# Sample rows of the value projection split over two halves of the contraction in one PSUM bank, with the sum and the hand-back on other engines

A Trainium2 kernel in raw Bass, reviewed for correctness before it was run.

## The reference

~~~python
import math
import jax, jax.numpy as jnp
from jax import lax
import numpy as np
D_MODEL = 1024
BATCH = 1
SEQ = 512
DEPTH = 1
DEC_BATCH = 8
DEC_SEQ = 8
PAST_LEN = 2048
PAGE_SIZE = 128
M_HEADS = 4
M_HEAD_DIM = 128
M_WIDTH = M_HEADS * M_HEAD_DIM
M_CHUNK = 64
CONV_WIDTH = 4
QK_WIDTH = 2 * M_WIDTH
A_HEADS = 4
A_HEAD_DIM = 128
A_GROUP_WIDTH = A_HEADS * A_HEAD_DIM
WINDOWS = (128, 512, 2048)
DILATIONS = (1, 4, 16)
N_GROUPS = 3
A_OUT_WIDTH = A_GROUP_WIDTH
IN_SPLITS = (QK_WIDTH, M_WIDTH, M_WIDTH, M_HEADS, M_HEADS) + (A_GROUP_WIDTH,) * (3 * N_GROUPS) + (D_MODEL, D_MODEL)
D_IN = sum(IN_SPLITS)
P_HEADS = 8
P_QDIM = 256
P_HALF = P_QDIM // 2
P_NKEYS = 128
P_EXPERTS = P_NKEYS * P_NKEYS
P_TOPK = 16
P_TOKEN_BLOCK = 256
RMS_EPS = 1e-6
kernel_name = 'hybrid_mlstm_dilated_attn_peer_step'
def _rmsnorm(x, g):
    x32 = x.astype(jnp.float32)
    y = x32 * lax.rsqrt(jnp.mean(x32 * x32, axis=-1, keepdims=True) + RMS_EPS)
    return (y * g.astype(jnp.float32)).astype(x.dtype)
def _softmax_lse(s):
    m = jnp.max(s, axis=-1, keepdims=True)
    e = jnp.exp(s - m)
    l = jnp.sum(e, axis=-1, keepdims=True)
    return e / l, (m + jnp.log(l))[..., 0]
def _causal_conv(u, state, w, b):
    L = u.shape[1]
    uu = jnp.concatenate([state.astype(u.dtype), u], axis=1)
    out = b + w[0] * uu[:, 0:L]
    for j in range(1, CONV_WIDTH):
        out = out + w[j] * uu[:, j:j + L]
    return out, uu[:, L:]
def _mlstm_chunkwise(q, k, v, ipre, logf, C0, n0, m0):
    B, H, L, _ = q.shape
    lc = math.gcd(L, M_CHUNK)
    nc = L // lc
    def chunks(t):
        return jnp.moveaxis(t.reshape(t.shape[:2] + (nc, lc) + t.shape[3:]), 2, 0)
    causal = jnp.tril(jnp.ones((lc, lc), dtype=bool))
    def step(carry, inp):
        C, n, m = carry
        qc, kc, vc, ic, fc = inp
        b = jnp.cumsum(fc, axis=-1)
        dmat = b[..., :, None] - b[..., None, :] + ic[..., None, :]
        dmat = jnp.where(causal, dmat, -jnp.inf)
        inter = b + m[..., None]
        mt = jnp.maximum(inter, jnp.max(dmat, axis=-1))
        w_in = jnp.exp(dmat - mt[..., None])
        w_prev = jnp.exp(inter - mt)
        s = jnp.einsum('bhtd,bhsd->bhts', qc, kc) * w_in
        num = jnp.einsum('bhts,bhsv->bhtv', s, vc) + w_prev[..., None] * jnp.einsum('bhtk,bhkv->bhtv', qc, C)
        den = jnp.sum(s, axis=-1) + w_prev * jnp.einsum('bhtk,bhk->bht', qc, n)
        h = num / jnp.maximum(jnp.abs(den), jnp.exp(-mt))[..., None]
        m_new = mt[..., -1]
        w_end = jnp.exp(b[..., -1:] - b + ic - m_new[..., None])
        decay = jnp.exp(b[..., -1] + m - m_new)
        C_new = decay[..., None, None] * C + jnp.einsum('bhs,bhsk,bhsv->bhkv', w_end, kc, vc)
        n_new = decay[..., None] * n + jnp.einsum('bhs,bhsk->bhk', w_end, kc)
        return (C_new, n_new, m_new), h
    (C, n, m), hs = lax.scan(step, (C0, n0, m0),
                             (chunks(q), chunks(k), chunks(v), chunks(ipre), chunks(logf)))
    h = jnp.moveaxis(hs, 0, 2).reshape(B, H, L, v.shape[-1])
    return h, C, n, m
def _band_dilated_attn(q, k, v, window, dil):
    B, S, H, hd = q.shape
    nw = window // dil
    ls = S // dil
    blk = min(nw, ls)
    nb = -(-ls // blk)
    lp = nb * blk
    def sub(t, front):
        t = t.astype(jnp.float32).reshape(B, ls, dil, H, hd)
        return jnp.pad(t, ((0, 0), (front, lp - ls), (0, 0), (0, 0), (0, 0)))
    qs = sub(q, 0).reshape(B, nb, blk, dil, H, hd)
    ks = sub(k, blk).reshape(B, nb + 1, blk, dil, H, hd)
    vs = sub(v, blk).reshape(B, nb + 1, blk, dil, H, hd)
    kb = jnp.concatenate([ks[:, :-1], ks[:, 1:]], axis=2)
    vb = jnp.concatenate([vs[:, :-1], vs[:, 1:]], axis=2)
    s = jnp.einsum('bnqrhd,bnkrhd->bnrhqk', qs, kb) * (hd ** -0.5)
    qi = jnp.arange(blk)[:, None] + blk
    ki = jnp.arange(2 * blk)[None, :]
    dist = qi - ki
    kpos = jnp.arange(nb)[:, None, None] * blk + ki[None] - blk
    mask = (dist >= 0) & (dist <= nw) & (kpos >= 0)
    s = jnp.where(mask[None, :, None, None], s, -jnp.inf)
    p, lse = _softmax_lse(s)
    o = jnp.einsum('bnrhqk,bnkrhd->bnqrhd', p, vb)
    o = o.reshape(B, lp, dil, H, hd)[:, :ls].reshape(B, S, H, hd)
    lse = lse.transpose(0, 1, 4, 2, 3).reshape(B, lp, dil, H)[:, :ls].reshape(B, S, H)
    return o, lse
def _gathered_dilated_attn(q, k, v, buf, window, dil):
    T = q.shape[1]
    Wb = buf.shape[1]
    nw = window // dil
    ek = jnp.concatenate([buf[:, :, 0].astype(k.dtype), k], axis=1)
    ev = jnp.concatenate([buf[:, :, 1].astype(v.dtype), v], axis=1)
    idx = Wb + jnp.arange(T)[:, None] - dil * jnp.arange(nw + 1)[None, :]
    valid = idx >= 0
    idx = jnp.maximum(idx, 0)
    kg = ek[:, idx].astype(jnp.float32)
    vg = ev[:, idx].astype(jnp.float32)
    s = jnp.einsum('bthd,btjhd->bthj', q.astype(jnp.float32), kg) * (q.shape[-1] ** -0.5)
    s = jnp.where(valid[None, :, None, :], s, -jnp.inf)
    p, lse = _softmax_lse(s)
    o = jnp.einsum('bthj,btjhd->bthd', p, vg)
    new_buf = jnp.stack([ek[:, -Wb:], ev[:, -Wb:]], axis=2)
    return o, lse, new_buf
def _peer(h, wq, k1, k2, u, v):
    T = h.shape[0]
    blk = math.gcd(T, P_TOKEN_BLOCK)
    def one_block(hb):
        q = (hb @ wq).reshape(blk, P_HEADS, P_QDIM).astype(jnp.float32)
        s1 = jnp.einsum('thd,nd->thn', q[..., :P_HALF], k1.astype(jnp.float32))
        s2 = jnp.einsum('thd,nd->thn', q[..., P_HALF:], k2.astype(jnp.float32))
        v1, i1 = lax.top_k(s1, P_TOPK)
        v2, i2 = lax.top_k(s2, P_TOPK)
        cand = (v1[..., :, None] + v2[..., None, :]).reshape(blk, P_HEADS, P_TOPK * P_TOPK)
        cidx = (i1[..., :, None] * P_NKEYS + i2[..., None, :]).reshape(blk, P_HEADS, P_TOPK * P_TOPK)
        sc, pos = lax.top_k(cand, P_TOPK)
        eidx = jnp.take_along_axis(cidx, pos, axis=-1)
        g = jax.nn.softmax(sc, axis=-1)
        act = jax.nn.gelu(jnp.einsum('td,thkd->thk', hb, u[eidx]).astype(jnp.float32), approximate=False)
        return jnp.einsum('thk,thkd->td', (g * act).astype(hb.dtype), v[eidx])
    out = lax.map(one_block, h.reshape(T // blk, blk, h.shape[-1]))
    return out.reshape(T, h.shape[-1])
def _layer(x, c, state, prm):
    B, L, _ = x.shape
    dt = x.dtype
    f32 = jnp.float32
    prompt = state is None
    if prompt:
        bufs = (None,) * N_GROUPS
        C0 = jnp.zeros((B, M_HEADS, M_HEAD_DIM, M_HEAD_DIM), f32)
        n0 = jnp.zeros((B, M_HEADS, M_HEAD_DIM), f32)
        m0 = jnp.zeros((B, M_HEADS), f32)
        conv_s = jnp.zeros((B, CONV_WIDTH - 1, QK_WIDTH), dt)
    else:
        bufs = state[:N_GROUPS]
        C0 = state[3].astype(f32)
        n0 = state[4].astype(f32)
        m0 = state[5].astype(f32)
        conv_s = state[6]
    mod = (jax.nn.silu(c) @ prm['w_ada'] + prm['b_ada'])[:, None, :]
    sh1, sc1, ga1, sh2, sc2, ga2 = jnp.split(mod, 6, axis=-1)
    h = _rmsnorm(x, prm['g_pre1']) * (1 + sc1) + sh1
    split_points = np.cumsum(IN_SPLITS)[:-1].tolist()
    parts = jnp.split(h @ prm['w_in'], split_points, axis=-1)
    qk, conv_new = _causal_conv(parts[0], conv_s, prm['conv_w'], prm['conv_b'])
    qk = jax.nn.silu(qk)
    def heads(t):
        return t.reshape(B, L, M_HEADS, M_HEAD_DIM).transpose(0, 2, 1, 3).astype(f32)
    qm = heads(qk[..., :M_WIDTH])
    km = heads(qk[..., M_WIDTH:]) * (M_HEAD_DIM ** -0.5)
    vm = heads(parts[1])
    ipre = (parts[3] + prm['b_igate']).astype(f32).transpose(0, 2, 1)
    logf = jax.nn.log_sigmoid((parts[4] + prm['b_fgate']).astype(f32)).transpose(0, 2, 1)
    hm, C1, n1, m1 = _mlstm_chunkwise(qm, km, vm, ipre, logf, C0, n0, m0)
    hm = hm.transpose(0, 2, 1, 3) * jax.nn.sigmoid(parts[2].astype(f32)).reshape(B, L, M_HEADS, M_HEAD_DIM)
    hm = hm * lax.rsqrt(jnp.mean(hm * hm, axis=-1, keepdims=True) + RMS_EPS)
    hm = (hm.reshape(B, L, M_WIDTH) * prm['mh_norm_g'].astype(f32)).astype(dt)
    branch_a = hm @ prm['w_a']
    outs, lses, new_bufs = [], [], []
    for g in range(N_GROUPS):
        qa, ka, va = (t.reshape(B, L, A_HEADS, A_HEAD_DIM) for t in parts[5 + 3 * g:8 + 3 * g])
        if prompt:
            o, lse = _band_dilated_attn(qa, ka, va, WINDOWS[g], DILATIONS[g])
            keep = min(WINDOWS[g], L)
            nbuf = jnp.stack([ka[:, L - keep:], va[:, L - keep:]], axis=2)
        else:
            o, lse, nbuf = _gathered_dilated_attn(qa, ka, va, bufs[g], WINDOWS[g], DILATIONS[g])
        outs.append(o)
        lses.append(lse)
        new_bufs.append(nbuf)
    wgt = jax.nn.softmax(jnp.stack(lses), axis=0)
    oa = jnp.einsum('gblh,gblhd->blhd', wgt, jnp.stack(outs)).reshape(B, L, A_OUT_WIDTH).astype(dt)
    branch_b = oa @ prm['w_b']
    merged = jax.nn.sigmoid(parts[14]) * branch_a + jax.nn.sigmoid(parts[15]) * branch_b
    x = x + ga1 * _rmsnorm(merged @ prm['w_out'], prm['g_post1'])
    h2 = _rmsnorm(x, prm['g_pre2']) * (1 + sc2) + sh2
    f = _peer(h2.reshape(B * L, D_MODEL), prm['peer_wq'], prm['peer_k1'], prm['peer_k2'],
              prm['peer_u'], prm['peer_v']).reshape(B, L, D_MODEL)
    x = x + ga2 * _rmsnorm(f, prm['g_post2'])
    return x, (new_bufs[0], new_bufs[1], new_bufs[2], C1, n1, m1, conv_new)
def setup_inputs(seed: int = 0) -> dict:
    key = jax.random.key(seed)
    ks = jax.random.split(key, 40)
    f32 = jnp.float32
    def nrm(k, shape, scale):
        return jax.random.normal(k, shape, f32) * scale
    def gain(k, shape):
        return 1.0 + 0.02 * jax.random.normal(k, shape, f32)
    D = D_MODEL
    inp = {}
    inp['x_prompt'] = nrm(ks[0], (BATCH, SEQ, D), 1.0)
    inp['x_sample'] = nrm(ks[1], (DEC_BATCH, DEC_SEQ, D), 1.0)
    for g in range(N_GROUPS):
        inp['cache_win%d_kv' % g] = nrm(ks[2 + g], (DEPTH, DEC_BATCH, min(WINDOWS[g], PAST_LEN), 2, A_HEADS, A_HEAD_DIM), 1.0)
    inp['state_mlstm_C'] = nrm(ks[5], (DEPTH, DEC_BATCH, M_HEADS, M_HEAD_DIM, M_HEAD_DIM), 0.1)
    inp['state_mlstm_n'] = nrm(ks[6], (DEPTH, DEC_BATCH, M_HEADS, M_HEAD_DIM), 0.5)
    inp['state_mlstm_m'] = jax.random.uniform(ks[7], (DEPTH, DEC_BATCH, M_HEADS), f32, 0.0, 2.0)
    inp['state_conv'] = nrm(ks[8], (DEPTH, DEC_BATCH, CONV_WIDTH - 1, QK_WIDTH), 1.0)
    inp['c_prompt'] = nrm(ks[9], (BATCH, D), 1.0)
    inp['c_sample'] = nrm(ks[10], (DEC_BATCH, D), 1.0)
    inp['w_ada'] = nrm(ks[11], (DEPTH, D, 6 * D), 0.5 * D ** -0.5)
    inp['b_ada'] = nrm(ks[12], (DEPTH, 6 * D), 0.02)
    inp['g_pre1'] = gain(ks[13], (DEPTH, D))
    inp['g_post1'] = gain(ks[14], (DEPTH, D))
    inp['g_pre2'] = gain(ks[15], (DEPTH, D))
    inp['g_post2'] = gain(ks[16], (DEPTH, D))
    inp['w_in'] = nrm(ks[17], (DEPTH, D, D_IN), D ** -0.5)
    inp['conv_w'] = nrm(ks[18], (DEPTH, CONV_WIDTH, QK_WIDTH), CONV_WIDTH ** -0.5)
    inp['conv_b'] = nrm(ks[19], (DEPTH, QK_WIDTH), 0.02)
    inp['b_igate'] = nrm(ks[20], (DEPTH, M_HEADS), 0.1)
    inp['b_fgate'] = jnp.linspace(3.0, 6.0, M_HEADS, dtype=f32)[None] + nrm(ks[21], (DEPTH, M_HEADS), 0.1)
    inp['mh_norm_g'] = gain(ks[22], (DEPTH, M_WIDTH))
    inp['w_a'] = nrm(ks[23], (DEPTH, M_WIDTH, D), M_WIDTH ** -0.5)
    inp['w_b'] = nrm(ks[24], (DEPTH, A_OUT_WIDTH, D), A_OUT_WIDTH ** -0.5)
    inp['w_out'] = nrm(ks[25], (DEPTH, D, D), D ** -0.5)
    inp['peer_wq'] = nrm(ks[26], (DEPTH, D, P_HEADS * P_QDIM), D ** -0.5)
    inp['peer_k1'] = nrm(ks[27], (DEPTH, P_NKEYS, P_HALF), P_HALF ** -0.5)
    inp['peer_k2'] = nrm(ks[28], (DEPTH, P_NKEYS, P_HALF), P_HALF ** -0.5)
    inp['peer_u'] = nrm(ks[29], (DEPTH, P_EXPERTS, D), D ** -0.5)
    inp['peer_v'] = nrm(ks[30], (DEPTH, P_EXPERTS, D), (P_HEADS * P_TOPK) ** -0.5)
    return inp
def reference(x_prompt, x_sample, cache_win0_kv, cache_win1_kv, cache_win2_kv,
              state_mlstm_C, state_mlstm_n, state_mlstm_m, state_conv,
              c_prompt, c_sample, w_ada, b_ada, g_pre1, g_post1, g_pre2, g_post2,
              w_in, conv_w, conv_b, b_igate, b_fgate, mh_norm_g, w_a, w_b, w_out,
              peer_wq, peer_k1, peer_k2, peer_u, peer_v):
    yp, ys = x_prompt, x_sample
    new_p, new_s = [], []
    for layer in range(DEPTH):
        prm = {
            'w_ada': w_ada[layer], 'b_ada': b_ada[layer],
            'g_pre1': g_pre1[layer], 'g_post1': g_post1[layer],
            'g_pre2': g_pre2[layer], 'g_post2': g_post2[layer],
            'w_in': w_in[layer], 'conv_w': conv_w[layer], 'conv_b': conv_b[layer],
            'b_igate': b_igate[layer], 'b_fgate': b_fgate[layer], 'mh_norm_g': mh_norm_g[layer],
            'w_a': w_a[layer], 'w_b': w_b[layer], 'w_out': w_out[layer],
            'peer_wq': peer_wq[layer], 'peer_k1': peer_k1[layer], 'peer_k2': peer_k2[layer],
            'peer_u': peer_u[layer], 'peer_v': peer_v[layer],
        }
        yp, sp = _layer(yp, c_prompt, None, prm)
        ys, ss = _layer(ys, c_sample, (cache_win0_kv[layer], cache_win1_kv[layer], cache_win2_kv[layer],
                                       state_mlstm_C[layer], state_mlstm_n[layer], state_mlstm_m[layer],
                                       state_conv[layer]), prm)
        new_p.append(sp)
        new_s.append(ss)
    win0_p, win1_p, win2_p, C_p, n_p, m_p, conv_p = (jnp.stack(z) for z in zip(*new_p))
    win0_s, win1_s, win2_s, C_s, n_s, m_s, conv_s = (jnp.stack(z) for z in zip(*new_s))
    return (yp, ys, win0_p, win1_p, win2_p, C_p, n_p, m_p, conv_p,
            win0_s, win1_s, win2_s, C_s, n_s, m_s, conv_s)
_drawn_inputs = setup_inputs
def setup_inputs(seed=0):
    import zlib
    import numpy as np
    out = dict(_drawn_inputs(seed))
    spreads = {}
    factors = {}
    for name, (base, spread) in spreads.items():
        noise = np.random.default_rng([zlib.crc32(name.encode()), seed]).standard_normal(out[name].shape)
        drawn = base * np.exp(spread * noise) if base else spread * noise
        out[name] = __import__('jax').numpy.asarray(drawn.astype(out[name].dtype))
    for name, factor in factors.items():
        out[name] = (out[name] * factor).astype(out[name].dtype)
    return out
~~~

## The kernel before

This version passed the check below.

Parts that the change does not touch are left out, as marked.

~~~python
from contextlib import ExitStack
import numpy as np
import concourse.bass as bass
from concourse import mybir
F32 = mybir.dt.float32
U32 = mybir.dt.uint32
ALU = mybir.AluOpType
ACT = mybir.ActivationFunctionType
AX = mybir.AxisListType.X
P = 128
D = 1024
KD = D // P
SEQ = 512
PT = SEQ // P
NS, LS = 8, 8
TS = NS * LS
T = SEQ + TS
TH = T // 2
H = 4
G = 3
WINDOWS = (128, 512, 2048)
DILATIONS = (1, 4, 16)
RES = (1, 4, 8)
CW = 4
PH = 8
TOPK = 16
NKEYS = 128
SLOTS = PH * TOPK
EPS = 1e-6
SCALE = float(P) ** -0.5
NEG = -1e30
NC = NS + 1
CHUNK = 512
NR = 3
NCH = PT + 1
def tile_rows(i):
    return P if i < PT else TS
def heads_of(i):
    return PH if i < PT else PH // 2
def tile_cols(i):
    return slice(i * P, i * P + tile_rows(i))
def key_cols(i):
# ... lines 43 to 45 left out
NKMAX = max(sum(n for _, _, n, _ in key_cols(i)) for i in range(PT))
def constants():
    t = np.arange(P)[:, None]
    dist = SEQ - P + t - np.arange(SEQ)[None, :]
    masks = np.stack([np.where((dist >= 0) & (dist <= WINDOWS[g]) & (dist % DILATIONS[g] == 0), 0.0, NEG)
                      for g in range(G)], 1)
    tok = np.arange(TS)
# ... lines 53 to 74 left out
    for h in range(H):
        sel[h, h] = 1.0
    f = lambda a: np.ascontiguousarray(a, dtype=np.float32)
    return {
        "c_ident": f(np.eye(P)), "c_masks": f(masks), "c_smask": f(smask.reshape(P, -1)),
        "c_tri": f(tri), "c_stri": f(stri), "c_carry": f(np.tile(carry, (H, 1))),
        "c_restart": f(np.tile(restart, (H, 1))), "c_sel": f(sel.reshape(H, H * P)),
        "c_block": f((seq[:, None] == np.arange(NS)[None, :])),
        "c_fold": f(np.tile(np.eye(TS), (P // TS, 1))),
        "c_fold9": f(np.tile(np.eye(32)[:, :NC], (4, 1))),
        "c_iota": f(np.tile(np.arange(TOPK), (P, 1))),
    }
def broadcast_mid(ap, n, at):
    dims = [list(x) for x in ap.ap]
    return bass.AP(ap.tensor, ap.offset, dims[:at] + [[0, n]] + dims[at:])
class Shared:
    pass
# ... lines 92 to 113 left out
def modulated_input(nc, k, d, n, held):
    ORDER = (0, 2, 1, 3)
    HALF = KD // 2
    x = n.x
    with ExitStack() as ctx:
        sb = lambda n, s, dt=F32: ctx.enter_context(nc.sbuf_tensor(n, s, dt))
        w = sb("ada_w", [P, len(ORDER), KD, CHUNK])
        cT = sb("ada_cT", [P, KD, NC])
        part = sb("ada_part", [P, len(ORDER), CHUNK])
        fold9 = sb("ada_fold9", [P, NC])
        bcol = sb("ada_bcol", [P, 2, KD])
# ... lines 125 to 128 left out
        ready = [k.sem(f"ada_w_ready{r}") for r in range(len(ORDER))]
        s_c, s_pad, s_silu, s_mm, s_part, s_fold, s_mod, s_chain, s_ident, s_const, s_x, s_sq, s_ms, s_rt, s_xn, s_tr, s_ev, s_in, s_shift = (
            k.sem("ada_" + name) for name in ("c", "pad", "silu", "mm", "part", "fold", "mod", "chain", "ident", "const", "x",
                                              "sq", "ms", "rt", "xn", "turned", "taken", "input", "shift"))
        ps = k.ps
        SAMPLE, FOLD, TURN = 2, 3, 4
        with nc.Block() as block:
            @block.sync
            def _(sp):
                sp.dma_start(cT[:], d["cT"]).then_inc(s_c, 16)
                sp.dma_start(x[:, 0:PT, :], d["x_prompt"].rearrange("(t p) n -> p t n", p=P)).then_inc(s_x, 16)
                sp.dma_start(x[0:TS, PT, :], d["x_sample"]).then_inc(s_x, 16)
                for at, chunk in enumerate(ORDER):
                    sp.dma_start(w[:, at], d["w_ada"][chunk]).then_inc(ready[at], 16)
                for r in range(held.slots):
                    sp.dma_start(held.w[:, r], d["w_attn_qk"][r]).then_inc(held.ready[r], 16)
                held.loaded = held.slots
            @block.scalar
            def _(act):
# ... lines 148 to 162 left out
                for c in range(KD):
                    act.wait_ge(s_tr, c + 1)
                    act.activation(k.hT[:, c, 0:SEQ], ps[:, TURN + c % 4, :], ACT.Copy).then_inc(s_ev, 1)
                act.wait_ge(s_ev, KD)
                for half in range(2):
                    act.wait_ge(s_mod, half + 1)
                    for c in (half * HALF, half * HALF + 1):
                        ins = act.activation(k.hT[:, c, 0:SEQ], k.hT[:, c, 0:SEQ], ACT.Identity, scale=k.scale1[:, c, 0:1],
                                             bias=k.shift1[:, c, 0:1])
                ins.then_inc(s_in, 1)
                act.wait_ge(s_in, 1)
            @block.tensor
            def _(pe):
                def chunk(at):
# ... lines 177 to 179 left out
                    for step in range(2):
                        for j in range(4):
                            c = 2 * j + step
                            mm = pe.matmul(ps[32 * j:32 * j + 32, at % 2, :], k.cs[:, c, :], w[:, at, c, :],
                                           start=step == 0, stop=step == 1)
                    mm.then_inc(s_mm, 1)
                def fold(at):
                    pe.wait_ge(s_part, at + 1)
                    for b in range(HALF):
                        o = (at * HALF + b) * NC
                        mm = pe.matmul(ps[:, FOLD, o:o + NC], part[:, at, b * P:(b + 1) * P], fold9[:], start=True, stop=True)
                    mm.then_inc(s_fold, 1)
                pe.wait_ge(s_silu, 1)
# ... lines 193 to 196 left out
                for c in range(KD):
                    if c >= 4:
                        pe.wait_ge(s_ev, c - 3)
                    for i in range(PT):
                        pe.transpose(ps[:, TURN + c % 4, i * P:(i + 1) * P], x[:, i, c * P:(c + 1) * P], k.ident[:])
# ... lines 202 to 212 left out
            def _(dve):
                chain = Chain(dve, s_chain)
                def take(at):
                    dve.wait_ge(s_mm, at + 1)
                    dve.tensor_copy(part[:, at, :], ps[:, at % 2, :]).then_inc(s_part, 1)
                def modulation(half):
                    cs = slice(half * HALF, (half + 1) * HALF)
                    dve.wait_ge(s_fold, 2 * half + 2)
                    src = lambda a: ps[:, FOLD, (2 * half + a) * HALF * NC:(2 * half + a + 1) * HALF * NC].rearrange(
                        "p (c n) -> p c n", n=NC)
                    dve.tensor_tensor(k.shift1[:, cs, :], src(0), broadcast_mid(bcol[:, 0, cs], NC, 2), ALU.add)
# ... lines 224 to 227 left out
                def prompt(half):
                    for c in (half * HALF + 2, half * HALF + 3):
                        ins = dve.tensor_scalar(k.hT[:, c, 0:SEQ], k.hT[:, c, 0:SEQ], k.scale1[:, c, 0:1],
                                                k.shift1[:, c, 0:1], ALU.mult, ALU.add)
                    return ins
                def sample(half):
                    cs = slice(half * HALF, (half + 1) * HALF)
                    out = k.hT[:, cs, SEQ:T].rearrange("p c (s l) -> p c s l", s=NS)
                    src = ps[:, SAMPLE, half * HALF * TS:(half + 1) * HALF * TS].rearrange("p (c s l) -> p c s l", c=HALF, s=NS)
                    chain.step(dve.tensor_tensor(out, src, broadcast_mid(k.scale1[:, cs, 1:NC], LS, 3), ALU.mult))
                    return dve.tensor_tensor(out, out, broadcast_mid(k.shift1[:, cs, 1:NC], LS, 3), ALU.add)
                dve.memset(k.cs[:], 0.0).then_inc(s_pad, 1)
                take(0)
                dve.wait_ge(s_sq, NCH)
                dve.tensor_scalar(ms[:, 0:PT], n.ss[:, 0:PT], 1.0 / D, EPS, ALU.mult, ALU.add).then_inc(s_ms, 1)
# ... lines 243 to 249 left out
                ins.then_inc(s_xn, 1)
                take(1)
                dve.wait_ge(s_const, 112)
                chain.step(dve.tensor_scalar(bcol[:, 1, :], bcol[:, 1, :], 1.0, None, ALU.add))
                modulation(0)
                dve.wait_ge(s_ev, KD)
                prompt(0)
                chain.step(sample(0))
                take(2)
                take(3)
                modulation(1)
                prompt(1)
                chain.step(sample(1))
class LateModulation:
    CHUNKS = 4 * D // CHUNK
    FIRST = 2 * D // CHUNK
    SLOTS = 1
    BANK = 7
    def __init__(self, nc, k, d, ctx):
        sb = lambda n, s: ctx.enter_context(nc.sbuf_tensor(n, s, F32, side="right"))
# ... lines 270 to 273 left out
        self.ready = [k.sem(f"late_w_ready{r}") for r in range(self.SLOTS)]
        self.s_mm, self.s_in, self.s_taken, self.s_rows, self.s_out = (
            k.sem("late_" + n) for n in ("mm", "in", "taken", "rows", "out"))
    def load(self, sp, chunks):
        for w in chunks:
            if w >= self.SLOTS:
                sp.wait_ge(self.s_mm, w - self.SLOTS + 1)
            sp.dma_start(self.ring[:, w % self.SLOTS], self.d["w_ada"][self.FIRST + w]).then_inc(
                self.ready[w % self.SLOTS], 16)
    def load_rows(self, sp):
        sp.dma_start(self.bias[:], self.d["b_late"]).then_inc(self.s_in, 16)
        sp.dma_start(self.gain[:], self.d["g_late"]).then_inc(self.s_in, 16)
    def product(self, pe, w):
        pe.wait_ge(self.ready[w % self.SLOTS], 16 * (w // self.SLOTS + 1))
        if w >= 4:
            pe.wait_ge(self.s_taken, w // 4)
        for c in range(KD):
            for j in range(4):
                mm = pe.matmul(self.k.ps[32 * j:32 * j + 32, self.BANK, (w % 4) * P:(w % 4 + 1) * P], self.k.cs[:, c, :],
                               self.ring[:, w % self.SLOTS, c, j * P:(j + 1) * P], start=c == 0, stop=c == KD - 1)
        mm.then_inc(self.s_mm, 1)
    def take(self, dve, half):
        o, mid = half * CHUNK, half * CHUNK + CHUNK // 2
        rows, gain = self.rows, self.gain
        dve.wait_ge(self.s_in, 32)
        dve.wait_ge(self.s_mm, 4 * half + 4)
        dve.tensor_tensor(rows[:, o:o + CHUNK], self.k.ps[:, self.BANK, :], self.bias[:, o:o + CHUNK],
                          ALU.add).then_inc(self.s_taken, 1)
        dve.wait_ge(self.s_taken, half + 1)
        if half == 0:
            dve.tensor_tensor(rows[:, o:mid], rows[:, o:mid], gain[:, o:mid], ALU.mult).then_inc(self.s_rows, 1)
        else:
            dve.scalar_tensor_tensor(rows[:, o:mid], rows[:, o:mid], 1.0, gain[:, o:mid], ALU.add,
                                     ALU.mult).then_inc(self.s_rows, 1)
            dve.tensor_tensor(rows[:, mid:], rows[:, mid:], gain[:, mid:], ALU.mult).then_inc(self.s_rows, 1)
    def store(self, sp):
        sp.wait_ge(self.s_rows, 3)
        for j in range(4):
            dst = self.d["rows"].rearrange("n a (w j x) -> n (a w) j x", w=2, j=4)[:, :, j, :]
            sp.dma_start(dst, self.rows[32 * j:32 * j + NC, :].rearrange("n (w x) -> n w x", x=P)).then_inc(self.s_out, 16)
        sp.wait_ge(self.s_out, 64)
def weight_ring(nc, k, name, ctx, slots, side=None):
    ring = Shared()
    ring.w = ctx.enter_context(nc.sbuf_tensor(name + "_ring", [P, slots, KD, CHUNK], F32, side=side))
    ring.ready = [k.sem(f"{name}_w_ready{r}") for r in range(slots)]
    ring.slots, ring.loaded = slots, 0
    return ring
def project(nc, k, name, rhsT, jobs, early=None, late=None, masks=None):
    units = []
    for n, (kind, _, _) in enumerate(jobs):
        units += [(n, j) for j in range(CHUNK // P if kind == "feature" else NCH)]
    last_unit = {}
    for u, (n, _) in enumerate(units):
        last_unit[n] = u
    with ExitStack() as ctx:
        held = early or weight_ring(nc, k, name, ctx, NR)
        wring, ready, slots = held.w, held.ready, held.slots
        s_mm, s_ev = k.sem(name + "_mm"), k.sem(name + "_taken")
        ps = k.ps
        with nc.Block() as block:
            @block.gpsimd
            def _(pool):
                for u in range(len(units)):
                    if k.rolls:
                        pool.wait_ge(s_mm, u + 1)
                        dst, src = k.rolls.pop()
                        pool.dma_start(dst, src).then_inc(k.s_roll, 16)
            @block.sync
            def _(sp):
                if masks:
                    masks.load(sp)
                if late:
                    late.load(sp, range(1))
                    late.load_rows(sp)
                for n in range(held.loaded, len(jobs)):
                    if n >= slots:
                        sp.wait_ge(s_mm, last_unit[n - slots] + 1)
                    sp.dma_start(wring[:, n % slots], jobs[n][1]).then_inc(ready[n % slots], 16)
                    if late:
                        late.load(sp, range(n - slots + 1, n - slots + 2))
                if late:
                    late.load(sp, range(len(jobs) - slots + 1, late.CHUNKS))
                    late.store(sp)
            @block.tensor
            def _(pe):
                for u, (n, j) in enumerate(units):
                    if j == 0:
                        pe.wait_ge(ready[n % slots], 16 * (n // slots + 1))
                    if u >= 2:
                        pe.wait_ge(s_ev, u - 1)
                    w = wring[:, n % slots]
                    for c in range(KD):
                        on = dict(start=c == 0, stop=c == KD - 1)
                        if jobs[n][0] == "feature":
                            wc = w[:, c, j * P:(j + 1) * P]
                            pe.matmul(ps[:, u % 2, 0:TH], wc, rhsT[:, c, 0:TH], **on)
                            mm = pe.matmul(ps[:, 2 + u % 2, 0:TH], wc, rhsT[:, c, TH:T], **on)
                        else:
                            r = tile_rows(j)
                            mm = pe.matmul(ps[0:r, u % 2, :], rhsT[:, c, tile_cols(j)], w[:, c, :], **on)
                    mm.then_inc(s_mm, 1)
                    if late and u % 4 == 2 and u // 4 < late.CHUNKS:
                        late.product(pe, u // 4)
            @block.vector
            def _(dve):
                if late:
                    late.take(dve, 0)
                    late.take(dve, 1)
            @block.scalar
            def _(act):
                for u, (n, j) in enumerate(units):
                    act.wait_ge(s_mm, u + 1)
                    if jobs[n][0] == "feature":
                        ins = jobs[n][2](act, j, (ps[:, u % 2, 0:TH], ps[:, 2 + u % 2, 0:TH]))
                    else:
                        r = tile_rows(j)
                        ins = jobs[n][2](act, j, r, ps[0:r, u % 2, :])
                    ins.then_inc(s_ev, 1)
def attention_projections(nc, k, d, a, held, late):
    jobs = []
    for n in range(2 * G):
        def take(act, j, halves, n=n):
            act.activation(a.qk[:, H * n + j, 0:TH], halves[0], ACT.Copy)
            act.activation(a.qk[:, H * n + j, TH:SEQ], halves[1][:, 0:SEQ - TH], ACT.Copy)
            return act.activation(k.qkS[:, H * n + j, :], halves[1][:, SEQ - TH:], ACT.Copy)
        jobs.append(("feature", d["w_attn_qk"][n], take))
    for g in range(G):
        def take(act, j, r, res, g=g):
            return act.activation(a.v[:, j, g, :] if j < PT else k.vS[:, g, :], res, ACT.Copy)
        jobs.append(("token", d["w_attn_v"][g], take))
    project(nc, k, "ap", k.hT, jobs, held, late, a.masks)
class Masks:
    def __init__(self, nc, k, d, ctx):
        self.d = d
        self.tile = ctx.enter_context(nc.sbuf_tensor("pa_masks", [P, G, SEQ], F32))
        self.loaded = k.sem("pa_masks")
    def load(self, sp):
        sp.dma_start(self.tile[:], self.d["c_masks"]).then_inc(self.loaded, 16)
    def of(self, g, n):
        return self.tile[:, g, SEQ - n:]
class MlstmProjections:
    SLOTS = 2
    BANK = 6
    WIDE = CHUNK // 2
    def __init__(self, nc, k, d, m, ctx):
        self.k, self.m = k, m
        self.ring = ctx.enter_context(nc.sbuf_tensor("mp_ring", [P, self.SLOTS, KD, self.WIDE], F32))
        self.ready = [k.sem(f"mp_w_ready{r}") for r in range(self.SLOTS)]
        self.s_mm, self.s_taken = k.sem("mp_mm"), k.sem("mp_taken")
        self.weights = d["w_mlstm"]
        self.loads = 8
        self.pieces, self.last = [], []
        for load in range(self.loads):
            self.pieces += [(load, j) for j in range(4 if load < 4 else NCH)]
            self.last.append(len(self.pieces))
        self.done_pe = self.done_act = 0
    def load(self, sp):
        for n in range(self.loads):
            if n >= self.SLOTS:
                sp.wait_ge(self.s_mm, self.last[n - self.SLOTS])
            sp.dma_start(self.ring[:, n % self.SLOTS], self.weights[n]).then_inc(self.ready[n % self.SLOTS], 16)
    def product(self, pe, count):
        for u in range(self.done_pe, self.done_pe + count):
            n, j = self.pieces[u]
            if j == 0:
                pe.wait_ge(self.ready[n % self.SLOTS], 16 * (n // self.SLOTS + 1))
            if u >= 2:
                pe.wait_ge(self.s_taken, u - 1)
            w, hT, bank = self.ring[:, n % self.SLOTS], self.k.hT, self.BANK + u % 2
            for c in range(KD):
                on = dict(start=c == 0, stop=c == KD - 1)
                if n < 4:
                    mm = pe.matmul(self.k.ps[:, bank, 0:TH], w[:, c, j // 2 * P:(j // 2 + 1) * P],
                                   hT[:, c, j % 2 * TH:(j % 2 + 1) * TH], **on)
                else:
                    mm = pe.matmul(self.k.ps[0:tile_rows(j), bank, 0:self.WIDE], hT[:, c, tile_cols(j)], w[:, c, :], **on)
            mm.then_inc(self.s_mm, 1)
        self.done_pe += count
    def take(self, act, count):
        m = self.m
        for u in range(self.done_act, self.done_act + count):
            n, j = self.pieces[u]
            res = self.k.ps[:, self.BANK + u % 2, :]
            act.wait_ge(self.s_mm, u + 1)
            if n < 4:
                b = 2 * n + j // 2
                if j % 2 == 0:
                    ins = act.activation(m.raw[:, b, CW - 1:CW - 1 + TH], res[:, 0:TH], ACT.Copy)
                else:
                    act.activation(m.raw[:, b, CW - 1 + TH:CW - 1 + SEQ], res[:, 0:SEQ - TH], ACT.Copy)
                    out = m.rawS[:, b].rearrange("p (s l) -> p s l", s=NS)[:, :, CW - 1:CW - 1 + LS]
                    ins = act.activation(out, res[:, SEQ - TH:TH].rearrange("p (s l) -> p s l", s=NS), ACT.Copy)
            else:
                r, o = tile_rows(j), n % 2 * self.WIDE
                out, how = (m.v, ACT.Copy) if n < 6 else (m.o, ACT.Sigmoid)
                ins = act.activation(out[0:r, j, o:o + self.WIDE], res[0:r, 0:self.WIDE], how)
            ins.then_inc(self.s_taken, 1)
        self.done_act += count
def prompt_attention(nc, k, d, a, m):
    steps = [(i, h) for i in range(PT) for h in range(H)]
    N = len(steps)
    with ExitStack() as ctx:
        sb = lambda n, s, dt=F32: ctx.enter_context(nc.sbuf_tensor(n, s, dt))
# ... lines 477 to 490 left out
        with nc.Block() as block:
# ... lines 492 to 506 left out
            def _(pe):
# ... lines 508 to 515 left out
                scores(0)
                for s, (i, h) in enumerate(steps):
                    if s + 1 < N:
                        scores(s + 1)
# ... lines 520 to 537 left out
            def _(dve):
                chain = Chain(dve, s_chain)
                dve.wait_ge(a.masks.loaded, 16)
                for s, (i, h) in enumerate(steps):
                    dve.wait_ge(s_s, s + 1)
                    if s >= 2:
                        dve.wait_ge(s_t, s - 1)
                    for g, first, n, at in key_cols(i):
                        ins = dve.tensor_tensor_reduce(prob[:, s % 2, at:at + n], ps[:, g, 0:n],
                                                       a.masks.of(g, n), 1.0, 2 * NEG,
                                                       ALU.add, ALU.max, mx[:, s, g:g + 1])
                    chain.step(ins)
# ... lines 550 to 557 left out
            def _(act):
                def turned(s):
                    i, h = steps[s]
                    nk = sum(n for _, _, n, _ in key_cols(i))
                    mp.take(act, first_pieces[s])
                    act.wait_ge(s_t, s + 1)
                    if s >= 2:
                        act.wait_ge(s_pv, s - 1)
                    for b in range(0, nk, 512):
                        m = min(512, nk - b)
                        ins = act.activation(probT[:, s % 2, b:b + m], flat[:, b:b + m], ACT.Copy)
                    ins.then_inc(s_te, 1)
                    mp.take(act, 1)
                    act.wait_ge(s_pv, s + 1)
                    act.activation(k.oaT[:, h, i * P:(i + 1) * P], pv, ACT.Copy).then_inc(s_o, 1)
                for s, (i, h) in enumerate(steps):
                    nk = sum(n for _, _, n, _ in key_cols(i))
                    act.wait_ge(s_max, s + 1)
# ... lines 576 to 580 left out
class SampleAttention:
    UNITS = ([(0, 0)] + [(1, r) for r in range(RES[1])], [(2, r) for r in range(4)], [(2, r) for r in range(4, RES[2])])
    PARTS = len(UNITS)
    ALL = sum(UNITS, [])
    NW = len(ALL) * H
    NZ = 2
    SR = 3
    QUADS = 2
    AQ = NS // QUADS
    QT = AQ * LS
    OLD, NEW = G * P, G * TS
    SCORES, NEWS = 5, 7
    TURNED, OUT, SUMS = 5, 7, 3
    def __init__(self, nc, k, d, ctx):
        self.k, self.d = k, d
        sb = lambda n, s: ctx.enter_context(nc.sbuf_tensor(n, s, F32))
# ... lines 597 to 605 left out
        (self.s_zero, self.s_mask, self.s_used, self.s_spread, self.s_news, self.s_nb, self.s_exp, self.s_norm, self.s_turned,
         self.s_taken, self.s_chain, self.s_out) = (
            k.sem("sa_" + n) for n in ("zero", "mask", "used", "spread", "news", "max", "exp", "norm", "turned", "taken",
                                       "chain", "out"))
        self.jobs = [(v, s, part) for v in range(2) for s in range(NS) for part in range(self.PARTS)]
    def load(self, sp, jobs):
        d, ring = self.d, self.ring
        for n in jobs:
            v, s, part = self.jobs[n]
            if n >= self.SR:
                sp.wait_ge(self.s_used, n - self.SR + 1)
            units = self.UNITS[part]
            if v == 0:
                src = d["kcacheA"][s] if part == 0 else d["kcacheB"][s][:, (part - 1) * 4 * H * P:part * 4 * H * P]
                sp.dma_start(ring[:, n % self.SR, 0:len(units) * H * P], src).then_inc(self.ready[n % self.SR], 16)
            else:
                for g in sorted({g for g, _ in units}):
                    mine = [(u, r) for u, (g_, r) in enumerate(units) if g_ == g]
                    at, first, many = mine[0][0], mine[0][1], len(mine)
                    dst = ring[:, n % self.SR, at * H * P:(at + many) * H * P].rearrange("p (r n) -> p r n", r=many)
# ... lines 626 to 630 left out
    def places(self, n, g):
        QT = self.QT
        o = [u[0] for u in self.ALL].index(g) * H * QT + QT - LS
        step = H * QT + 1
        v = self.spread[:, n % self.NZ, o:o + RES[g] * step].rearrange("p (r x) -> p r x", x=step)[:, :, 0:H * QT]
# ... lines 636 to 657 left out
    def zeros(self, pe, bank, first, n):
        for h in range(H):
            pe.matmul(self.k.ps[h * self.QT:(h + 1) * self.QT, bank, first:first + n], self.spread[:, 0, self.NW * self.QT:],
                      self.k.hT[:, 0, 0:n], start=True, stop=False, skip_group_check=True)
    def begin(self, pe):
        k, QT = self.k, self.QT
# ... lines 664 to 674 left out
    def product(self, pe, n):
# ... lines 676 to 679 left out
        w = 0
        for part, units in enumerate(self.UNITS):
            slot = (n * self.PARTS + part) % self.SR
            self.arrived[slot] += 32 if v and part == 0 else 16
            pe.wait_ge(self.ready[slot], self.arrived[slot])
            for u, (g, r) in enumerate(units):
                last = s % self.AQ == self.AQ - 1 and r == RES[g] - 1 and (v == 0 or g == G - 1)
                for h in range(H):
# ... lines 688 to 725 left out
    def take_new(self, act):
# ... lines 727 to 730 left out
        act.activation(self.pT[:].rearrange("p a n -> p (a n)"),
                       ps[:, self.TURNED:self.TURNED + 2, :].rearrange("p b n -> p (b n)")[:, 0:self.QUADS * G * P],
                       ACT.Copy).then_inc(self.s_taken, 1)
    def new_values(self, pe):
        k, QT = self.k, self.QT
# ... lines 736 to 743 left out
    def take_sums(self, act):
        act.wait_ge(self.s_used, 2 * NS * self.PARTS)
        act.activation(self.sc[:, 0, 0:self.QUADS * P], self.k.ps[:, self.OUT, 0:self.QUADS * P],
                       ACT.Copy).then_inc(self.s_taken, 1)
    def turn_sums(self, pe):
        pe.wait_ge(self.s_taken, 2)
# ... lines 750 to 760 left out
    def store_new(self, sp):
        k, d = self.k, self.d
        for g in range(G):
            sp.dma_start(d["kT_s"][g], k.qkS[:, (2 * g + 1) * H:(2 * g + 2) * H, :]).then_inc(self.s_out, 16)
        sp.dma_start(d["v_s"], k.vS[0:TS]).then_inc(self.s_out, 16)
    def stored(self, sp):
        sp.wait_ge(self.s_out, 16 * (G + 1))
A_, W_, E_, X_ = range(4)
CG_LOADS = (NS + 1) * SampleAttention.PARTS
def conv_and_gates(nc, k, d, m, sa):
    RAWS = NS * (CW - 1 + LS)
    with ExitStack() as ctx:
        sb = lambda n, s, dt=F32: ctx.enter_context(nc.sbuf_tensor(n, s, dt))
# ... lines 774 to 957 left out
class Merge:
    COLS = slice(0, 2 * P)
    UNITS = 2 * KD
    ORDER = tuple(range(1, 2 * KD, 2)) + tuple(range(0, 2 * KD, 2))
    GATE, BRANCH = 5, 6
    def __init__(self, nc, k, d, o, ctx):
        self.k, self.d, self.o = k, d, o
        self.sig = ctx.enter_context(nc.sbuf_tensor("mg_sig", [P, 2, GROUPED], F32))
# ... lines 966 to 988 left out
    def sigmoid(self, act, t):
# ... lines 990 to 994 left out
        act.activation(self.sig[:, t % 2, :], self.k.ps[:, self.GATE, self.COLS], ACT.Sigmoid).then_inc(self.s_sig, 1)
    def take(self, dve, t):
        b, sig, merged = t % KD, self.sig[:, t % 2, :], self.o.merged
        dve.wait_ge(self.s_sig, t + 1)
# ... lines 999 to 1004 left out
def mlstm_and_merge(nc, k, d, m, sa, o):
    LAST = NCH - 1
    before_sums = lambda c: 2 * c - 1
    after_sums = lambda c: 2 * c
    TAIL = 2 * LAST + 1
    with ExitStack() as ctx:
        sb = lambda n, s, dt=F32: ctx.enter_context(nc.sbuf_tensor(n, s, dt))
        C = sb("ml_C", [P, H, P])
# ... lines 1013 to 1034 left out
        UPDATE = ((1, 2), (3, 7), (1, 2), (3, 7))
# ... lines 1036 to 1292 left out
GROUP = 2
GROUPED = GROUP * P
REST = T - GROUPED
BLOCKS = ([(i, h) for h in range(PH) for i in range(GROUP)] + [(i, h) for h in range(PH) for i in range(GROUP, PT)]
          + [(PT, h) for h in range(heads_of(PT))])
FINAL = {i: b for b, (i, _) in enumerate(BLOCKS)}
ROUNDS = 2 * PH
QUERY_BANK, SCORE_BANK, SUM_BANK, SIDE_BANK = 0, 1, 2, 6
# ... lines 1301 to 1326 left out
RING = 10
BATCH = 2
PER = TOPK // BATCH
SIDE_FIRST, SIDE_EARLY = 2, 2
FIRST_ROUTE, ROUTE, SCORE, SCORED = 3, 6, 2, 4
SQUARE, MEAN, ROOT, FINISH = 2, 3, 4, 5
WIDE = RING + 2
GROWN = 46 * RING
# ... lines 1335 to 1340 left out
def output_and_experts(nc, k, d, e, front):
    with ExitStack() as ctx:
        sb = lambda n, s, dt=F32: ctx.enter_context(nc.sbuf_tensor(n, s, dt))
# ... lines 1344 to 1395 left out
        with nc.Block() as block:
            @block.sync
            def _(sp):
# ... lines 1399 to 1410 left out
                for g in range(PER * FINAL[PT]):
# ... lines 1412 to 1436 left out
                    if tile and tile[1] == 0:
                        i = tile[0]
                        sp.wait_ge(s_mm, i + 1)
                        src = d["x_prompt"][i * P:(i + 1) * P] if i < PT else d["x_sample"]
                        sp.dma_start(e.x1[0:tile_rows(i), i, :], src).then_inc(front.s_xr[i - GROUP], 16)
# ... lines 1442 to 1457 left out
            def _(pool):
                for b in range(len(BLOCKS)):
                    pool.wait_ge(s_idx, b + 1)
                    for j in range(TOPK):
                        n = b * TOPK + j
                        if n == 0:
                            pool.wait_ge(s_mm, GROUP)
                        if n == GROWN:
                            pool.wait_ge(s_q, query_count(ROUNDS, 0))
# ... lines 1467 to 1472 left out
            def _(pe):
# ... lines 1474 to 1496 left out
                def product(i):
                    for n in range(2):
                        if i == 0:
                            pe.wait_ge(front.s_w[n], 16)
                        for c in range(KD):
                            mm = pe.matmul(ps[:, 2 * i + n, :], front.merged[:, c, tile_cols(i)], front.w[:, n, c, :],
                                           start=c == 0, stop=c == KD - 1)
                    mm.then_inc(s_mm, 1)
                def turn(i):
                    r, bank = tile_rows(i), 4 + 2 * i if i < GROUP else SIDE_BANK
# ... lines 1507 to 1538 left out
                def rest_rows(i):
# ... lines 1540 to 1543 left out
                    for c in range(KD):
                        mm = pe.transpose(ps[0:r, SIDE_BANK + c // 4, (c % 4) * P:(c % 4 + 1) * P], e.x1[:, i, c * r:(c + 1) * r],
                                          k.ident[:])
                    mm.then_inc(s_mm, 1)
                product(0)
                product(1)
# ... lines 1550 to 1596 left out
            def _(act):
# ... lines 1598 to 1607 left out
                def scores_taken(b):
# ... lines 1609 to 1611 left out
                    act.activation(sc[:, b % 2].rearrange("p a n -> p (a n)"), ps[:, SCORE_BANK, 0:2 * P],
                                   ACT.Copy).then_inc(s_sct, 1)
                def route_exp(b):
                    act.wait_ge(s_nt, b + 1)
# ... lines 1616 to 1645 left out
                def product_squares(i):
                    r, bank = tile_rows(i), 2 * i if i < GROUP else SIDE_BANK
                    act.wait_ge(s_mm, i + 1)
                    for n in range(2):
                        chain.step(act.activation(e.h2[0:r, i, 0:CHUNK], ps[0:r, bank + n, :], ACT.Square,
# ... lines 1651 to 1661 left out
                def turned(i):
                    r, bank = tile_rows(i), 4 + 2 * i if i < GROUP else SIDE_BANK
                    act.wait_ge(s_tr, i + 1)
                    src = ps[:, bank:bank + 2, :].rearrange("p b (c t) -> p (b c) t", t=P)
                    act.activation(e.h2T[:, :, tile_cols(i)], src[:, :, 0:r], ACT.Copy).then_inc(s_tt, 1)
                def rest_sigmoid(u):
                    act.wait_ge(s_gate, u + 1)
# ... lines 1669 to 1673 left out
                def rest_copied(f):
                    act.wait_ge(s_out_mm, f + 1)
                    src, n = ps[:, SIDE_BANK + f % 2, :], REST - TS
                    act.activation(e.x1[:, GROUP:PT, f * P:(f + 1) * P], src[:, 0:n].rearrange("p (t n) -> p t n", n=P), ACT.Copy)
                    act.activation(e.x1[:, PT, f * TS:(f + 1) * TS], src[:, n:REST], ACT.Copy).then_inc(s_yT, 1)
                product_squares(0)
                norm_root(0, 0)
# ... lines 1681 to 1733 left out
            def _(dve):
                chain = Chain(dve, s_chain)
                def top16(values, rest_, out, index):
                    chain.step(dve.max(out[:, 0:8], values))
                    dve.max_index(index[:, 0:8], out[:, 0:8], values)
# ... lines 1739 to 1881 left out
def build(nc, d):
    with ExitStack() as ctx:
        sb = lambda n, s, dt=F32, c=ctx: c.enter_context(nc.sbuf_tensor(n, s, dt))
        k = Shared()
        k.early = []
        def early_sem(n):
            k.early.append(nc.alloc_semaphore(n))
            return k.early[-1]
        k.s_roll = ctx.enter_context(nc.semaphore("rolled"))
        k.sem = early_sem
        k.ps = ctx.enter_context(nc.psum_tensor("ps", [P, 8, 512], F32))
# ... lines 1893 to 1904 left out
        with ExitStack() as att, ExitStack() as beside:
# ... lines 1906 to 1913 left out
            with ExitStack() as pa:
# ... lines 1915 to 1922 left out
                o.unit = ctx.enter_context(nc.sbuf_tensor("side_unit", [P, 2, KD + H, P], F32, side="right"))
                o.merged = ctx.enter_context(nc.sbuf_tensor("merged", [P, KD, GROUPED], F32, side="right"))
                k.keep = nc.sbuf_top
                ms = lambda n, s: ml.enter_context(nc.sbuf_tensor(n, s, F32, side="right"))
                m = Shared()
                m.v, m.o = ms("m_v", [P, NCH, H * P]), ms("m_o", [P, NCH, H * P])
                rs = lambda n, s: raws.enter_context(nc.sbuf_tensor(n, s, F32, side="right"))
                m.raw, m.rawS = rs("m_raw", [P, 2 * H, CW - 1 + SEQ]), rs("m_rawS", [P, 2 * H, NS * (CW - 1 + LS)])
                prompt_attention(nc, k, d, a, m)
            nc.clear_and_free_semaphores(k.early)
            nc.all_engine_barrier()
            k.sem = lambda n: ctx.enter_context(nc.semaphore(n))
# ... lines 1935 to 1939 left out
            ls = lambda n, s: att.enter_context(nc.sbuf_tensor(n, s, F32))
# ... lines 1941 to 1968 left out
def kernel(**inputs):
# ... lines 1970 to 1972 left out
    W = H * P
# ... lines 1974 to 1979 left out
    def by_block(v):
        return np.repeat(v.reshape(-1, 4, P).transpose(1, 0, 2).reshape(4, -1), 32, 0)
    def part(i, n=1):
        return w_in[:, at[i]:at[i + n]]
    attn = [part(5 + 3 * g + j) for g in range(G) for j in range(2)]
# ... lines 1985 to 2024 left out
    d = {n: nc.dram_tensor("in_" + n, x.shape, mybir.dt.from_np(x.dtype), kind="ExternalInput").ap()
         for n, x in ins.items()}
    d.update({n: nc.dram_tensor("out_" + n, s, F32, kind="ExternalOutput").ap() for n, s in outs.items()})
    d["rows"] = nc.dram_tensor("rows", (NC, 4, D), F32, kind="Internal").ap()
# ... lines 2029 to 2048 left out
~~~

## The change

The last token unit of each value projection has only 64 sample rows, so a plain matmul uses half of the array's columns. The change puts contraction chunks 0–3 on output partitions 0–63 and chunks 4–7 on partitions 64–127, interleaved so that the two column halves can run together. VectorE then copies the upper half into `k.vS` and adds the lower half, interleaved with its late-modulation work. ScalarE still returns the bank to TensorE through the same `s_ev` count.

~~~diff
--- before.py
+++ after.py
@@ -317,9 +317,9 @@
     ring.w = ctx.enter_context(nc.sbuf_tensor(name + "_ring", [P, slots, KD, CHUNK], F32, side=side))
     ring.ready = [k.sem(f"{name}_w_ready{r}") for r in range(slots)]
     ring.slots, ring.loaded = slots, 0
     return ring
-def project(nc, k, name, rhsT, jobs, early=None, late=None, masks=None):
+def project(nc, k, name, rhsT, jobs, early=None, late=None, masks=None, samples=None):
     units = []
     for n, (kind, _, _) in enumerate(jobs):
         units += [(n, j) for j in range(CHUNK // P if kind == "feature" else NCH)]
     last_unit = {}
@@ -327,9 +327,10 @@
         last_unit[n] = u
     with ExitStack() as ctx:
         held = early or weight_ring(nc, k, name, ctx, NR)
         wring, ready, slots = held.w, held.ready, held.slots
-        s_mm, s_ev = k.sem(name + "_mm"), k.sem(name + "_taken")
+        s_mm, s_ev, s_half, s_whole = (k.sem(f"{name}_{n}") for n in ("mm", "taken", "half", "whole"))
+        folded = [u for u, (n, j) in enumerate(units) if jobs[n][0] == "token" and j == PT]
         ps = k.ps
         with nc.Block() as block:
             @block.gpsimd
             def _(pool):
@@ -361,8 +362,16 @@
                         pe.wait_ge(ready[n % slots], 16 * (n // slots + 1))
                     if u >= 2:
                         pe.wait_ge(s_ev, u - 1)
                     w = wring[:, n % slots]
+                    if u in folded:
+                        for c in range(KD // 2):
+                            for part in range(2):
+                                cc = c + part * KD // 2
+                                mm = pe.matmul(ps[part * TS:(part + 1) * TS, u % 2, :], rhsT[:, cc, tile_cols(j)], w[:, cc, :],
+                                               start=c == 0, stop=c == KD // 2 - 1)
+                        mm.then_inc(s_mm, 1)
+                        continue
                     for c in range(KD):
                         on = dict(start=c == 0, stop=c == KD - 1)
                         if jobs[n][0] == "feature":
                             wc = w[:, c, j * P:(j + 1) * P]
@@ -375,14 +384,24 @@
                     if late and u % 4 == 2 and u // 4 < late.CHUNKS:
                         late.product(pe, u // 4)
             @block.vector
             def _(dve):
-                if late:
-                    late.take(dve, 0)
-                    late.take(dve, 1)
+                taken = 0
+                for f, u in enumerate(folded):
+                    while late and taken < 2 and 4 * (4 * taken + 3) + 2 < u:
+                        late.take(dve, taken)
+                        taken += 1
+                    dve.wait_ge(s_mm, u + 1)
+                    dve.tensor_copy(samples(f), ps[TS:P, u % 2, :]).then_inc(s_half, 1)
+                    dve.wait_ge(s_half, f + 1)
+                    dve.tensor_tensor(samples(f), samples(f), ps[0:TS, u % 2, :], ALU.add).then_inc(s_whole, 1)
             @block.scalar
             def _(act):
                 for u, (n, j) in enumerate(units):
+                    if u in folded:
+                        act.wait_ge(s_whole, folded.index(u) + 1)
+                        act.sem_inc(s_ev, 1)
+                        continue
                     act.wait_ge(s_mm, u + 1)
                     if jobs[n][0] == "feature":
                         ins = jobs[n][2](act, j, (ps[:, u % 2, 0:TH], ps[:, 2 + u % 2, 0:TH]))
                     else:
@@ -398,11 +417,11 @@
             return act.activation(k.qkS[:, H * n + j, :], halves[1][:, SEQ - TH:], ACT.Copy)
         jobs.append(("feature", d["w_attn_qk"][n], take))
     for g in range(G):
         def take(act, j, r, res, g=g):
-            return act.activation(a.v[:, j, g, :] if j < PT else k.vS[:, g, :], res, ACT.Copy)
+            return act.activation(a.v[:, j, g, :], res, ACT.Copy)
         jobs.append(("token", d["w_attn_v"][g], take))
-    project(nc, k, "ap", k.hT, jobs, held, late, a.masks)
+    project(nc, k, "ap", k.hT, jobs, held, late, a.masks, lambda g: k.vS[:, g, :])
 class Masks:
     def __init__(self, nc, k, d, ctx):
         self.d = d
         self.tile = ctx.enter_context(nc.sbuf_tensor("pa_masks", [P, G, SEQ], F32))
~~~

## The check

The check is the build for the chip, then a run in the instruction-level simulator with its race detector on. The run must end, and the outputs must be finite and agree with the reference within bounds. The ways it can end:

A. it passes
B. a data race: two accesses to the same memory (SBUF, PSUM or DRAM) that nothing orders, a PSUM bank conflict among them
C. a semaphore race: a wait that different increments can meet, or an increment or clear that is not ordered with a wait and can change what the wait sees
D. deadlock or hang: instructions wait on each other for ever, whether the build finds the cycle, the simulator stops, or the run times out
E. NaN or inf turns up in an output or on the way
F. wrong values: finite, but they differ from the reference by more than the check allows
G. a read of memory that was never written or still holds another tile's data, or an access out of bounds
H. the build refuses the kernel: no space, an operand or instruction that the hardware rules do not allow, or a check of the builder such as low-precision accumulation
I. the chip stops the program with an error

## The review, before the run

**Units.** Six feature jobs give units 0–23, and three token jobs of five give 24–38. `folded` is therefore [28, 33, 38], in banks 0, 1 and 0.

**Late work skipped by `continue`: safe.** `late.product` is issued at u = 2, 6, …, 30. None of these is a folded unit, and 38 // 4 = 9 is past `CHUNKS` = 8.

**Deadlock: none found.**
- On VectorE, take(0) comes before f=0, because 14 < 28.
- take(1) is held back at f=0, because 30 < 28 is false. It runs before f=1, because 30 < 33.
- PE reaches late product 7 at u=30 once `s_ev` is 29, which needs only fold 0. Product 4 needs only take(0).
- Every unit still increments `s_mm` once, so the weight-ring waits are unchanged.

**Matmul: safe.**
- `part * KD // 2` is 0 or 4, so chunks 0–7 are each used once.
- Outputs are 64×512 at partitions 0 and 64, one bank each. The two open accumulation groups lie in different quadrants, so neither `start` clears the other's bits. `modulated_input` already interleaves groups over quadrants.

**VectorE: safe.**
- Each instruction has one PSUM input.
- The copy moves partitions 64–127 to 0–63, all written by the matmuls. Both operands are 64×512, assuming `vS` has TS rows, as the old activation implies.
- The read of `samples(f)` after the copy is covered by `dve.wait_ge(s_half, f + 1)`.
- The changed order of the fp32 sum is negligible.

**Reuse of the folded bank: safe.** Unit 30 writes bank 0 after `s_ev` ≥ 29. That count needs the increment for unit 28, which follows `s_whole` and hence both VectorE reads. Banks 1 and 7 are separate from the folded bank 0.

**Least trusted: the mixed increments of `s_ev`.** Ordinary units use `ins.then_inc(s_ev, 1)`, which fires when the activation completes. Folded units use
`act.wait_ge(s_whole, folded.index(u) + 1)` then `act.sem_inc(s_ev, 1)`,
with no engine instruction attached. The Trainium skill's PSUM page says semaphore operations run on the sequencer, which waits only for earlier instructions to be dispatched, so such an increment is no signal that earlier engine work has finished.

Around unit 28:
- PE starts unit 28 after `s_ev` ≥ 27, meaning units 0–26 are taken. The activation for unit 27, reading bank 1, may still be running.
- PE finishes unit 28, VectorE copies and adds, and `s_whole` becomes 1. Nothing in that chain includes completion of activation 27.
- ACT's sequencer sees `s_whole` ≥ 1 and issues `sem_inc`. ACT has not waited on its own activation 27; there is no `act.wait_ge(s_ev, u)`.
- PE, at unit 29, waits for `s_ev` ≥ 28 before overwriting bank 1. That wait is meant to be met by activation 27. It can equally be met by 27 activations plus the bare increment.

So two unordered increments can meet the same wait. The second permits TensorE to write a bank that ScalarE is still reading. The same happens at unit 33: PE's wait for 33 at unit 34 can be met without activation 32, which reads bank 0. At unit 30, activation 29 would complete after 27 in ACT's queue, so that count is sound.

In nominal timing the activation ends long before the matmuls and both VectorE operations do, so the values should be right. A detector that works on ordering would still object. The code's own self-waits on one engine (`Chain`, `s_half`) suggest that it does not take issue order for completion. A pass remains possible if it treats every ACT increment as one ordered stream.

**Remaining risks.** Two more semaphores look affordable. `sem_inc` is not seen elsewhere in the visible code. A hidden second caller of `project` with token jobs would need `samples`; none is visible.

Chances: A 0.38, B 0.06, C 0.46, D 0.02, E 0.01, F 0.02, G 0.01, H 0.03, I 0.01.

Forecast: C.

## The result

The version failed with a semaphore race.

~~~text
SemaphoreRace: Activation (I-1359) increments semaphore 135:ap_taken from 28 to 29 and is not ordered after PE (I-1103)'s wait for it >= 28, which can be met by Activation (I-1357) (incremented it to 28) and also by this update: on hardware the wait may pass after either.
~~~

## The repair

A later version passed the same check. Against the failing version:

~~~diff
--- before.py
+++ after.py
@@ -393,18 +393,19 @@
                     dve.wait_ge(s_mm, u + 1)
                     dve.tensor_copy(samples(f), ps[TS:P, u % 2, :]).then_inc(s_half, 1)
                     dve.wait_ge(s_half, f + 1)
                     dve.tensor_tensor(samples(f), samples(f), ps[0:TS, u % 2, :], ALU.add).then_inc(s_whole, 1)
             @block.scalar
             def _(act):
                 for u, (n, j) in enumerate(units):
                     if u in folded:
                         act.wait_ge(s_whole, folded.index(u) + 1)
+                        act.wait_ge(s_ev, u)
                         act.sem_inc(s_ev, 1)
                         continue
                     act.wait_ge(s_mm, u + 1)
                     if jobs[n][0] == "feature":
                         ins = jobs[n][2](act, j, (ps[:, u % 2, 0:TH], ps[:, 2 + u % 2, 0:TH]))
                     else:
                         r = tile_rows(j)
                         ins = jobs[n][2](act, j, r, ps[0:r, u % 2, :])
                     ins.then_inc(s_ev, 1)
~~~

## Why

**The fault.** `s_ev` (`ap_taken`) is read as a count of taken units. PE's `pe.wait_ge(s_ev, u - 1)` means that units 0 to u-2 have been evacuated, so that bank `u % 2` is free. Before the change every increment was attached to the last activation of the unit's evacuation: `ins.then_inc(s_ev, 1)`. For a folded unit the new code has only

`act.wait_ge(s_whole, folded.index(u) + 1)`
`act.sem_inc(s_ev, 1)`

That wait covers VectorE's copy and add for the folded unit. It does not cover ACT's own activation of the unit before it.

**The numbers.** Six feature jobs give units 0 to 23 and three token jobs give 24 to 38, so `folded` is [28, 33, 38]. In the intended order the increment of unit u takes the count from u to u+1.

1. PE starts unit 28 once `s_ev` >= 27. Unit 27's activation, which reads bank 1, may still be running.
2. PE finishes unit 28. VectorE copies and adds, and `s_whole` becomes 1. Nothing in this chain waits for activation 27.
3. ACT's wait on `s_whole` passes and the bare increment is free to go.
4. PE, at unit 29, waits for `s_ev` >= 28 before it overwrites bank 1. That wait is meant to be met by activation 27. It can also be met by 27 activations and the bare increment.

This is the tool's message. The PE wait for 28 is unit 29's. `I-1357`, which "incremented it to 28", is unit 27's activation. `I-1359`, which goes "from 28 to 29", is the bare increment of unit 28. The tool executed the intended order and reports that nothing enforces it.

The same hole exists at unit 33, where PE's wait for 33 at unit 34 guards unit 32's read of bank 0. The tool's message names only the first case. Unit 38 has no successor in `units` whose wait its increment could meet early.

**The repair.** One line is added: `act.wait_ge(s_ev, u)`, between the `s_whole` wait and the increment. For unit 28, ACT now holds the increment until `s_ev` has reached 28. Only the activations of units 0 to 27 can bring it there, since the bare increment comes after the wait in ACT's own stream. The increment from 28 to 29 can therefore no longer be what raises the count to 28. Passing PE's wait at unit 29 once more implies that activation 27 is complete. For unit 33 the same line waits for 33, which includes unit 28's increment and activations 29 to 32.

This cures the ordering; it does not merely silence the report. It cannot deadlock: activation 27 stands before the new wait in ACT's code and needs only PE's unit 27, which precedes unit 28; activations 32 and 37 stand likewise before the waits of units 33 and 38.

The repair leaves the rest of the change as it was: the split matmuls over `part`, the VectorE copy and add, the schedule of `late.take`, and `s_half` and `s_whole`. The passing run clears them as far as the check reaches.

**What is not settled.** Moving the increment onto VectorE's add would not by itself order it after activation 27; not run. No run shows the premature wake-up actually happening, since the simulator reported a possible order.

## On a chip

It could do harm: the PSUM page of the Trainium skill says that a TensorE write and a ScalarE read meeting in one bank and quadrant are not arbitrated, but raise a collision error and mostly give the reader wrong data. In practice activation 27 would have to outlast all of PE's unit 28 and both VectorE instructions, so the code suggests that it would be rare; no chip run is shown.

## The review in hindsight

The review forecast C and was right, down to the unit, the count and the bank. The deciding step was to treat the two kinds of increment on `s_ev` as different things and then to look for the missing wait: "ACT has not waited on its own activation 27; there is no `act.wait_ge(s_ev, u)`." That is the very line the repair adds.

Two small gaps remain. It found the second instance at unit 33, but did not say why unit 38 is harmless: no PE wait follows it. It also left 0.38 on a pass, on the thought that the checker might take every ACT increment as one ordered stream. The code already leaned against that thought, as the review itself noted from `Chain` and `s_half`.

## What to carry to other kernels

When a semaphore counts finished work and one of its increments is replaced by a bare `sem_inc`, ask what orders that increment after the earlier increments, those from the same engine included. Program order on the engine is not enough: an attached increment fires at completion, a bare one need not wait for it. Take each waiter's threshold and see whether it can be reached with the new increment in and the intended one missing. Here a self-wait for the count the semaphore should already hold closed the gap; elsewhere, check that no other increment can bring the semaphore to that count.
